# A change to a kernel

A Trainium2 kernel in raw Bass. Each change is traced through the code before it is run; then its result is given, and at the end why.

## The inputs

From the reference program:

~~~python
D_MODEL = 1024
BATCH = 1
SEQ = 512
DEPTH = 2
DEC_BATCH = 8
DEC_SEQ = 1
PAST_LEN = 1024
PAGE_SIZE = 128
HEAD_DIM = 64
D_MIX = D_MODEL
SB_HEADS = D_MIX // (4 * HEAD_DIM)
RET_HEADS = D_MIX // (4 * HEAD_DIM)
NSA_HEADS = D_MIX // (2 * HEAD_DIM)
NSA_KV = NSA_HEADS // 4
NSA_REP = NSA_HEADS // NSA_KV
D_SB = SB_HEADS * HEAD_DIM
D_RET = RET_HEADS * HEAD_DIM
D_NSA = NSA_HEADS * HEAD_DIM
D_NSA_KV = NSA_KV * HEAD_DIM
D_FF = 4 * D_MODEL
ROPE_THETA = 500000.0
ROT_DIM = HEAD_DIM // 4
RET_THETA = 10000.0
RET_CHUNK = 128
Q_BLOCK = 128
BLK_CMP = 32
BLK_SEL = 64
TOP_N = 16
WINDOW = 512
FORCE_SCORE = 1.0e4
NEG = -1.0e30
EPS = 1e-6
kernel_name = 'hymba_style_sb_retention_nsa_decoder_step'
~~~

The reference program's inputs, by name, type and shape:

~~~text
x_prompt: float32 [1, 512, 1024]
x_sample: float32 [8, 1, 1024]
cache_sb_k: float32 [2, 80, 128, 4, 64]
cache_sb_v: float32 [2, 80, 128, 4, 64]
cache_cmp_k: float32 [2, 80, 128, 2, 64]
cache_cmp_v: float32 [2, 80, 128, 2, 64]
cache_slc_k: float32 [2, 80, 128, 2, 64]
cache_slc_v: float32 [2, 80, 128, 2, 64]
state_win_k: float32 [2, 8, 512, 2, 64]
state_win_v: float32 [2, 8, 512, 2, 64]
state_ret: float32 [2, 8, 4, 64, 64]
page_table: int32 [8, 8]
norm1_g: float32 [2, 1024]
w_in: float32 [2, 1024, 3096]
nsa_q_norm: float32 [2, 64]
nsa_k_norm: float32 [2, 3, 64]
cmp_pos_k: float32 [2, 32, 64]
cmp_pos_v: float32 [2, 32, 64]
cmp_w_k: float32 [2, 64, 64]
cmp_w_v: float32 [2, 64, 64]
w_out: float32 [2, 1024, 1024]
norm2_g: float32 [2, 1024]
w_up: float32 [2, 1024, 4096]
w_down: float32 [2, 4096, 1024]
~~~

## The kernel

This version passes the check below. Parts that the changes do not touch are left out, as marked.

~~~python
import math
from contextlib import ExitStack
import numpy as np
import concourse.bass as bass
from concourse import mybir
F32 = mybir.dt.float32
BF16 = mybir.dt.bfloat16
I32 = mybir.dt.int32
ALU = mybir.AluOpType
ACT = mybir.ActivationFunctionType
AXX = mybir.AxisListType.X
P = 128
# ... lines 13 to 16 left out
HD = 64
# ... lines 18 to 22 left out
WIN = 512
N_IN = 3096
SB_Q, SB_K, SB_V = 0, 256, 512
R_Q, R_K, R_V, R_G = 768, 1024, 1280, 1536
N_Q, C_K, C_V, S_K, S_V, W_K, W_V, N_G = 1792, 2304, 2432, 2560, 2688, 2816, 2944, 3072
T_SBQ, T_SBK, T_RQ, T_RK, T_NQ, T_SK, T_WK = 0, 2, 4, 6, 8, 12, 13
PACK = {0: 0, 1: 512, 3: 896, 2: 1024}
PACKED = 1280
IT_WIN, IT_KW, IT_K, IT_VW, IT_V, IT_WO, IT_UP, IT_DN, N_ITEMS = 0, 6, 7, 15, 16, 24, 26, 34, 42
CHUNKS = (3, 4, 5, 6, 1, 2, 0)
SLOTS = 3
SLOT = 4096
# ... lines 35 to 41 stand in the diff
for _n, _w in CONST_COLS:
    CONST_AT[_n] = (_at, _w)
    _at += _w
N_CONST = _at
N_KEEP = CONST_AT["sb_neg"][0]
def shape_constants():
    c = np.zeros((P, N_CONST), np.float32)
    def put(name, a):
        s, w = CONST_AT[name]
        c[:, s:s + w] = np.asarray(a, np.float32).reshape(P, w)
    i = np.arange(P)
    put("ident", np.eye(P))
    put("neg_suffix", -(i[:, None] >= i[None, :]).astype(np.float32))
    put("neg_later", -(i[:, None] > i[None, :]).astype(np.float32))
    put("neg_ones", -np.ones((P, P)))
    put("sb_mask", i[:, None] < i[None, :])
    put("ret_mask", i[:, None] <= i[None, :])
    put("sb_neg", np.where(i[:, None] < i[None, :], 0.0, NEG))
    put("nsa_neg", np.where(i[None, :] <= i[:, None], 0.0, NEG))
    pos = np.concatenate([np.arange(SEQ).reshape(4, P), np.full((1, P), PAST)]).astype(np.float32)
    for half, theta, cn, sn in ((32, 10000.0, "cos_r", "sin_r"), (8, 500000.0, "cos_n", "sin_n")):
        inv = np.exp(np.float32(-math.log(theta)) * np.arange(half, dtype=np.float32) / np.float32(half))
        ang = (pos[:, :, None] * inv.astype(np.float32)).astype(np.float32).transpose(1, 0, 2)
        put(cn, np.cos(ang))
        put(sn, np.sin(ang))
    lg = np.log1p(-np.exp2(-5.0 - np.arange(4)))
    dec = np.zeros((P, TILES, 8))
    for t in range(4):
        j = (t * P + i)[:, None]
        dec[:, t, 0:4] = np.exp(j * lg)
        dec[:, t, 4:8] = np.exp(-j * lg) / 8.0
    dec[:, 4, 0:4] = 1.0
    dec[:, 4, 4:8] = 1.0 / 8.0
    put("decay", dec)
    put("gam_last", np.broadcast_to(np.exp((SEQ - 1) * lg), (P, 4)))
    put("gam_one", np.exp(lg)[2 * np.arange(2)[None, :] + i[:, None] // 64])
    put("blk_ind", i[:, None] // 32 == np.arange(4)[None, :])
    put("blk_ind32", i[:, None] // 4 == np.arange(32)[None, :])
    put("sub_row", (i % 16)[:, None])
    put("grp", (i[:, None] // 4 == np.arange(64)[None, :] // 4))
# ... lines 82 to 87 stand in the diff
    q = np.arange(4)[None, :, None] * P + i[:, None, None]
    put("cmp_neg", np.where((np.arange(16)[None, None, :] + 1) * 32 - 1 <= q, 0.0, NEG))
    return c
def build(nc, ins, outs, consts):
    with ExitStack() as ctx:
# ... lines 93 to 97 left out
class Decoder:
    def __init__(self, nc, ctx, ins, outs, consts):
        self.nc, self.ctx, self.ins, self.outs, self.consts = nc, ctx, ins, outs, consts
# ... lines 101 to 104 left out
        self.tt = sb("tt", [P, 14, TOK])
        self.ring = sb("ring", [P, SLOTS, SLOT])
        self.cst = sb("cst", [P, N_KEEP])
        self.ident_b = sb("ident_b", [P, P], BF16)
        self.sb_neg_b = sb("sb_neg_b", [P, P], BF16)
        self.nsa_neg_b = sb("nsa_neg_b", [P, P], BF16)
        self.cmp_neg_b = sb("cmp_neg_b", [P, 64], BF16)
# ... lines 112 to 125 left out
        self.small = sb("small", [P, 104])
# ... lines 127 to 129 left out
        self.scr = sb("scr", [P, 3200])
# ... lines 131 to 133 left out
        self.ps = ctx.enter_context(nc.psum_tensor("ps", [P, 8, 512], F32))
        self.psf = self.ps[:].rearrange("p b n -> p (b n)")
        self.proj = self.big[:, 0:TILES * N_IN].rearrange("p (t n) -> p t n", n=N_IN)
        self.spare = self.big[:, TILES * N_IN:]
# ... lines 138 to 150 left out
    def sb(self, name, shape, dt=F32):
        return self.ctx.enter_context(self.nc.sbuf_tensor(name, shape, dt))
    def sem(self, name):
        s = self.ctx.enter_context(self.nc.semaphore(name))
        self.layer_sems.append(s)
        return s
    def c(self, name):
        s, w = CONST_AT[name]
        return self.cst[:, s:s + w]
# ... lines 160 to 173 left out
    def issue_until(self, sp, l, last):
        while self.issued < min(last, N_ITEMS):
# ... lines 176 to 183 left out
            dst, a = self.slot(i), self.ins
            lay = bass.ds(l, 1)
            if i < IT_KW:
                c = [c for c in CHUNKS if c < 6][i]
                src = a["w_in"][lay, :, c * 512:(c + 1) * 512].rearrange("o (k p) n -> p (o k) n", p=P)
                sp.dma_start(dst.rearrange("p (k n) -> p k n", k=KD), src).then_inc(ready, 16)
            elif i in (IT_KW, IT_VW):
                w = a["state_win_k" if i == IT_KW else "state_win_v"][lay]
                src = w.rearrange("o b (p j) g d -> p (o b) (j g d)", p=P)
                sp.dma_start(dst.rearrange("p (b n) -> p b n", b=NB), src).then_inc(ready, 16)
# ... lines 194 to 201 left out
            elif i < IT_DN:
                c = i - IT_UP
                src = a["w_up"][lay, :, c * 512:(c + 1) * 512].rearrange("o (k p) n -> p (o k) n", p=P)
                sp.dma_start(dst.rearrange("p (k n) -> p k n", k=KD), src).then_inc(ready, 16)
# ... lines 206 to 240 left out
    def setup(self):
# ... lines 242 to 244 left out
        with nc.Block() as block:
# ... lines 246 to 259 left out
            def _(dve):
# ... lines 261 to 265 left out
                dve.tensor_copy(self.ident_b[:], self.c("ident"))
# ... lines 267 to 269 left out
                dve.tensor_copy(self.cmp_neg_b[:], stage[:, 256:320]).then_inc(zeroed, 1)
# ... lines 271 to 289 left out
        def link(instr):
            n[0] += 1
            instr.then_inc(chain, 1)
            eng.wait_ge(chain, n[0])
# ... lines 294 to 299 left out
    def norm(self, name, gain, first=False):
# ... lines 301 to 305 left out
        scaled, turned, copied = (self.sem(name + s) for s in ("_scaled", "_turned", "_copied"))
        with nc.Block() as block:
            if first:
                @block.sync
                def _(sp):
# ... lines 311 to 328 left out
                    with nc.allow_non_contiguous_dma("small gains"):
                        for dst, src in loads:
                            sp.dma_start(dst, src).then_inc(self.small_ready, 16)
# ... lines 332 to 334 left out
                    for kv in "kv":
                        src = a[f"state_win_{kv}"][lay, :, 1:WIN].rearrange("o b w g d -> (o b) (w g d)")
                        dst = o[f"s_win_{kv}"][lay, :, 0:WIN - 1].rearrange("o b w g d -> (o b) (w g d)")
                        sp.dma_start(dst, src).then_inc(self.shift_done, 16)
                    sp.wait_ge(self.small_ready, self.n_small)
            @block.scalar
            def _(act):
# ... lines 342 to 351 left out
                act.activation(r, r, ACT.Exp, scale=-0.5).then_inc(root, 1)
            @block.vector
            def _(dve):
# ... lines 355 to 359 left out
                dve.tensor_scalar(ss, ss, 1.0 / D, EPS, ALU.mult, ALU.add).then_inc(var_ready, 1)
# ... lines 361 to 364 left out
                for t in range(TILES + 1):
                    if t < TILES:
                        n = rows(t)
                        if t >= 2:
                            dve.wait_ge(turned, t - 1)
                        dve.tensor_scalar(xn[0:n, t % 2, :], x[0:n, t, :], r[0:n, t:t + 1], None, ALU.mult
                                          ).then_inc(scaled, 1)
                    if t >= 1:
                        s, n = t - 1, rows(t - 1)
                        dve.wait_ge(turned, s + 1)
# ... lines 375 to 380 left out
            def _(pe):
                ident = self.c("ident")
                for t in range(TILES):
# ... lines 384 to 390 left out
                    ins.then_inc(turned, 1)
# ... lines 392 to 400 left out
    def project(self):
        nc, l, pj = self.nc, self.l, self.proj
        mm_done, out_ready = self.sem("proj_mm"), self.sem("proj_out")
        turned, t_copied = self.sem("qk_turned"), self.sem("qk_copied")
# ... lines 405 to 423 left out
        with nc.Block() as block:
# ... lines 425 to 428 left out
            def _(pe):
                ident = self.c("ident")
                v = 0
                def turn(t, blocks):
# ... lines 433 to 439 left out
                    ins.then_inc(turned, 1)
# ... lines 441 to 468 left out
            def _(act):
                v = 0
                def copy_turned(t, dst, nblk, scaled):
                    nonlocal v
                    n = rows(t)
                    act.wait_ge(turned, v + 1)
# ... lines 475 to 483 left out
                for i, c in enumerate(CHUNKS):
# ... lines 485 to 499 left out
                    if c == 6:
# ... lines 501 to 509 left out
                        act.activation(rs, rs, ACT.Exp, scale=-0.5).then_inc(root, 1)
# ... lines 511 to 519 left out
            def _(dve):
# ... lines 521 to 534 left out
                dve.tensor_scalar(ms, ms, 1.0 / HD, EPS, ALU.mult, ALU.add).then_inc(var_ready, 1)
# ... lines 536 to 584 left out
    def store_heads(self, sp):
        o, l, pj = self.outs, self.l, self.proj
        lay = bass.ds(l, 1)
        for name, c0, w in (("sb_k", SB_K, 256), ("sb_v", SB_V, 256), ("cmp_k", C_K, P), ("cmp_v", C_V, P),
                            ("slc_k", S_K, P), ("slc_v", S_V, P), ("win_k", W_K, P), ("win_v", W_V, P)):
            dst = o["p_" + name][lay].rearrange("o b (t p) h d -> p (o b t) (h d)", p=P)
            sp.dma_start(dst, pj[:, 0:4, c0:c0 + w]).then_inc(self.outputs_done, 16)
            if name.startswith("win"):
                dst = o["s_" + name][lay, :, WIN - 1:WIN].rearrange("o b w h d -> (o b w) (h d)")
            else:
                dst = o["s_" + name][lay].rearrange("o b s h d -> (o b s) (h d)")
            sp.dma_start(dst, pj[0:NB, 4, c0:c0 + w]).then_inc(self.outputs_done, 16)
    def stick_breaking_and_retention(self):
        nc, pj, o, a = self.nc, self.proj, self.outs, self.ins
        lay = bass.ds(self.l, 1)
        s_ready, copied, masked, pv_done = (self.sem(s) for s in ("ret_inner", "ret_copied", "ret_masked", "ret_pv"))
        st_mm, st_ready, var_ready, root = (self.sem(s) for s in ("ret_state_mm", "ret_state", "ret_var", "ret_root"))
        cleared, built, v_stored, v_read, st_new, o_mm, o_copied, o_stored, o_read, s_var_ready, s_root = (
# ... lines 603 to 606 left out
        sb_o_read, o_taken = self.sem("sb_out_read"), self.sem("ret_out_read")
# ... lines 608 to 610 left out
        lbuf, wbuf, ibuf = (self.xt[:, i * PACKED:(i + 1) * PACKED] for i in range(3))
        ebuf = self.scr[:, 0:PACKED]
# ... lines 613 to 616 left out
        mu, var, r, tmp = (self.small[:, 16 * i:16 * i + 16] for i in range(4))
# ... lines 618 to 622 left out
        s_sq = slot[0:NB, 3328:3584]
        s_mu, s_var, s_r, s_tmp = (self.small[0:NB, 64 + 4 * i:68 + 4 * i] for i in range(4))
        s_v = nc.dram_tensor("scratch_ret_v", [NB, 256], F32, kind="Internal").ap()
        s_o = nc.dram_tensor("scratch_ret_o", [32, HD], F32, kind="Internal").ap()
        s_g = nc.dram_tensor("scratch_gates", [NB, 24], F32, kind="Internal").ap()
        self.s_q = nc.dram_tensor("scratch_sb_q", [NB, 256], F32, kind="Internal").ap()
# ... lines 629 to 635 stand in the diff
                def scores(z, t_k, t_q, h):
                    p0 = (h % 2) * HD
                    for jb in (0, 1, 3, 2):
                        n = SEQ - jb * P
                        ins = pe.matmul(z[:, PACK[jb]:PACK[jb] + n],
                                        self.tt[p0:p0 + HD, t_k + h // 2, jb * P:(jb + 1) * P],
                                        self.tt[p0:p0 + HD, t_q + h // 2, jb * P:SEQ],
                                        start=(jb != 3), stop=True, skip_group_check=True)
                    return ins
                def products(bank, weights, v0, h):
                    for qb in range(4):
                        for jb in range(qb + 1):
                            a0 = PACK[jb] + (qb - jb) * P
                            ins = pe.matmul(out_of(bank, h, qb), weights[:, a0:a0 + P],
                                            pj[:, jb, v0 + h * HD:v0 + (h + 1) * HD],
                                            start=(jb == 0), stop=(jb == qb), skip_group_check=True)
                    return ins
                def sb_products(h):
                    if h >= 1:
                        pe.wait_ge(sb_o_read, h)
                    products(6, wbuf, SB_V, h).then_inc(sb_done, 1)
                for h in range(4):
                    if h >= 1:
                        pe.wait_ge(w_ready, h)
                    scores(sb_z, T_SBK, T_SBQ, h).then_inc(z_ready, 1)
                    if h >= 1:
                        pe.wait_ge(copied, h)
# ... lines 663 to 672 stand in the diff
                        pe.matmul(sb_z[:, a0:a0 + P], self.ident_b[:], self.sb_neg_b[:], start=False, stop=True,
                                  skip_group_check=True)
                        ins = pe.matmul(sb_z[:, a0:a0 + SEQ - jb * P], self.c("neg_suffix"),
                                        lbuf[:, a0:a0 + SEQ - jb * P], start=False, stop=True, skip_group_check=True)
                        for j2 in range(jb + 1, 4):
                            ins = pe.matmul(sb_z[:, a0 + (j2 - jb) * P:a0 + SEQ - jb * P], self.c("neg_ones"),
# ... lines 679 to 684 stand in the diff
                        ins = pe.matmul(self.ps[0:HD, 3, h * HD:(h + 1) * HD],
                                        pj[:, t, R_K + h * HD:R_K + (h + 1) * HD],
                                        pj[:, t, R_V + h * HD:R_V + (h + 1) * HD], start=(t == 0), stop=(t == 3),
                                        skip_group_check=True)
                ins.then_inc(st_mm, 1)
# ... lines 690 to 697 left out
                for i in range(8):
                    ins = pe.matmul(self.ps[:, 5, 4 * i:4 * i + 4], kw[:, i, :], self.c("blk_ind"), start=True,
                                    stop=True, skip_group_check=True)
                ins.then_inc(pooled, 1)
                pe.wait_ge(w_ready, 4)
                sb_products(3)
                pe.wait_ge(p_copied, 1)
# ... lines 705 to 710 stand in the diff
                    act.wait_ge(sb_done, h + 1)
                    act.activation(pj[:, 0:4, SB_Q + h * HD:SB_Q + (h + 1) * HD],
                                   self.ps[:, 6, (h % 2) * 256:(h % 2 + 1) * 256].rearrange("p (q d) -> p q d", q=4),
                                   ACT.Copy).then_inc(sb_o_read, 1)
                for h in range(4):
# ... lines 716 to 720 left out
                    act.activation(ebuf, ebuf, ACT.Exp, scale=-1.0).then_inc(e_ready, 1)
                    act.wait_ge(e_ready, h + 1)
                    act.activation(ebuf, ebuf, ACT.Ln, bias=1.0).then_inc(ln_ready, 1)
                    act.wait_ge(s_ready, h + 1)
                    if h >= 1:
                        act.wait_ge(pv_done, h)
                    act.activation(ibuf, ret_z, ACT.Copy).then_inc(copied, 1)
# ... lines 728 to 730 left out
                    act.activation(wbuf, sb_z, ACT.Exp).then_inc(w_ready, 1)
# ... lines 732 to 734 left out
                act.activation(r, r, ACT.Exp, scale=-0.5).then_inc(root, 1)
                take_sb_output(3)
                act.wait_ge(s_var_ready, 1)
                act.activation(s_r, s_var, ACT.Ln).then_inc(s_root, 1)
                act.wait_ge(s_root, 1)
                act.activation(s_r, s_r, ACT.Exp, scale=-0.5).then_inc(s_root, 1)
            @block.vector
            def _(dve):
                link = self.linker(dve, "ret_dve_chain")
                for i in range(8):
                    kv, t = divmod(i, 4)
                    src = pj[:, t, (C_K, C_V)[kv]:(C_K, C_V)[kv] + P].rearrange("p (g d) -> p g d", g=2)
                    pos = (self.pos_k, self.pos_v)[kv][:].unsqueeze(1).broadcast_to([P, 2, HD])
                    ins = dve.tensor_tensor(kw[:, i, :].rearrange("p (g d) -> p g d", g=2), src, pos, ALU.mult)
                ins.then_inc(weighted, 1)
                def sample_states():
                    dve.wait_ge(v_read, 48)
                    kt = self.tt[:, T_RK:T_RK + 2, SEQ:TOK].rearrange("p x b -> p b x").unsqueeze(3).broadcast_to(
# ... lines 753 to 755 left out
                    for x in range(2):
                        ins = dve.scalar_tensor_tensor(out=st[:, :, x, :], in0=st[:, :, x, :],
                                                       scalar=self.c("gam_one")[:, x:x + 1], in1=vb[:, :, x, :],
                                                       op0=ALU.mult, op1=ALU.add)
                    ins.then_inc(st_new, 1)
                def blocks_masked(buf, mask):
                    for jb in range(4):
                        d = buf[:, PACK[jb]:PACK[jb] + P]
                        ins = dve.tensor_tensor(d, d, self.c(mask), ALU.mult)
                    return ins
                for h in range(4):
# ... lines 767 to 769 left out
                    link(dve.scalar_tensor_tensor(out=lbuf, in0=sb_z, scalar=0.0, in1=ebuf, op0=ALU.max,
                                                  op1=ALU.add))
                    blocks_masked(lbuf, "sb_mask").then_inc(l_ready, 1)
                    dve.wait_ge(copied, h + 1)
                    blocks_masked(ibuf, "ret_mask").then_inc(masked, 1)
                    if h == 1:
                        sample_states()
                    dve.wait_ge(pv_done, h + 1)
                    dve.tensor_copy(
                        sq.rearrange("p (t h) d -> p t h d", t=4)[:, :, h, :],
                        self.ps[:, 7, (h % 2) * 256:(h % 2 + 1) * 256].rearrange("p (q d) -> p q d", q=4)
                        ).then_inc(o_taken, 1)
                    dve.wait_ge(o_taken, h + 1)
                    link(dve.tensor_reduce(mu.rearrange("p (t h) -> p t h", t=4)[:, :, h],
                                           sq.rearrange("p (t h) d -> p t h d", t=4)[:, :, h, :], AXX, ALU.add))
                link(dve.tensor_scalar(mu, mu, 1.0 / HD, None, ALU.mult))
                link(dve.tensor_tensor(sq, sq, mu.unsqueeze(2).broadcast_to([P, 16, HD]), ALU.subtract))
# ... lines 787 to 791 left out
                link(dve.tensor_reduce(var, sq, AXX, ALU.add))
                dve.tensor_scalar(var, var, 1.0 / HD, EPS, ALU.mult, ALU.add).then_inc(var_ready, 1)
# ... lines 794 to 796 left out
                dve.tensor_tensor(state.rearrange("p (h e) -> p h e", h=4),
                                  self.ps[0:HD, 3, 0:256].rearrange("p (h e) -> p h e", h=4),
                                  self.c("gam_last")[0:HD].unsqueeze(2).broadcast_to([HD, 4, HD]), ALU.mult
                                  ).then_inc(st_ready, 1)
                dve.wait_ge(root, 2)
                self.refine_rsqrt(dve, link, r, var, tmp)
                link(dve.tensor_tensor(xc, xc, r.rearrange("p (t h) -> p t h", t=4).unsqueeze(3).broadcast_to(
                    [P, 4, 4, HD]), ALU.mult))
                link(dve.tensor_tensor(pj[:, 0:4, R_Q:R_Q + 256], pj[:, 0:4, R_Q:R_Q + 256],
# ... lines 806 to 812 stand in the diff
                link(dve.tensor_reduce(s_mu, ov, AXX, ALU.add))
                link(dve.tensor_scalar(s_mu, s_mu, 1.0 / HD, None, ALU.mult))
                link(dve.tensor_tensor(ov, ov, s_mu.unsqueeze(2).broadcast_to([NB, 4, HD]), ALU.subtract))
                link(dve.tensor_tensor(s_sq, orow, orow, ALU.mult))
                link(dve.tensor_reduce(s_var, sv, AXX, ALU.add))
                dve.tensor_scalar(s_var, s_var, 1.0 / HD, EPS, ALU.mult, ALU.add).then_inc(s_var_ready, 1)
                dve.wait_ge(s_root, 2)
                self.refine_rsqrt(dve, link, s_r, s_var, s_tmp)
                link(dve.tensor_tensor(ov, ov, s_r.unsqueeze(2).broadcast_to([NB, 4, HD]), ALU.mult))
                link(dve.tensor_tensor(pj[0:NB, 4, R_Q:R_Q + 256], orow, pj[0:NB, 4, R_G:R_G + 256], ALU.mult))
            @block.sync
            def _(sp):
# ... lines 825 to 827 left out
                sp.dma_start(s_v, pj[0:NB, 4, R_V:R_V + 256]).then_inc(v_stored, 16)
# ... lines 829 to 841 left out
                dst = o["s_ret"][lay].rearrange("o b (x h) d e -> (h d) (o b) x e", h=2)
                for x in range(2):
                    sp.dma_start(dst[:, :, x, :], st[:, :, x, :]).then_inc(self.outputs_done, 16)
# ... lines 845 to 847 left out
                sp.dma_start(orow, s_o.rearrange("(b h) d -> b (h d)", b=NB)).then_inc(o_read, 16)
                sp.wait_ge(st_ready, 1)
                dst = o["p_ret"][lay].rearrange("o b h d e -> d (o b h) e")
                sp.dma_start(dst, state.rearrange("p (h e) -> p h e", h=4)).then_inc(self.outputs_done, 16)
                self.n_out += 48
                sp.wait_ge(o_read, 16)
                sp.wait_ge(self.outputs_done, self.n_out)
            @block.gpsimd
            def _(pool):
                pool.memset(self.q_wide[:], 0.0).then_inc(cleared, 1)
                pool.wait_ge(cleared, 1)
                for g in range(2):
# ... lines 860 to 862 left out
                    for x in range(2):
                        dst = self.q_wide[p, x * 256:x * 256 + 288].rearrange("p (b y) -> p b y", y=36)[:, :, 2 * x + g]
# ... lines 865 to 897 left out
    def prompt_sparse(self):
        pj = self.proj
        qk_done, nmax_ready, exp_done, turned = (self.sem(s) for s in ("ns_qk", "ns_negmax", "ns_exp", "ns_turned"))
        copied = [self.sem("ns_copied_dve"), self.sem("ns_copied_act")]
        pv_done, o_read = self.sem("ns_pv"), self.sem("ns_o_read")
        prob = [self.xt[:, 0:512], self.xt[:, 512:1024]]
        pt = [self.xt[:, 1024:1536], self.xt[:, 1536:2048]]
        otmp = self.xt[:, 2048:2560]
# ... lines 906 to 958 stand in the diff
                    ins.then_inc(pv_done, 1)
                yield
        def copy_probs(eng, w):
            qt, br, _ = units[w]
# ... lines 963 to 970 stand in the diff
                eng.activation(dst, src, ACT.Copy).then_inc(copied[1], 1)
        def act_steps(act):
# ... lines 973 to 986 stand in the diff
        def dve_steps(dve):
            link = self.linker(dve, "ns_dve_chain")
            for u in range(U + 2):
                if u < U:
                    qt, br, h = units[u]
# ... lines 992 to 1005 stand in the diff
                    if br == 0 and qt == 0:
                        link(dve.tensor_scalar(wgt, wgt, self.c("cmp_any"), None, ALU.mult))
                    link(dve.tensor_tensor(wgt, wgt, gate, ALU.mult))
                    dve.wait_ge(pv_done, w + 1)
                    acc = pj[:, qt, N_Q:N_Q + 512].rearrange("p (r g d) -> p g r d", r=4, g=2)
                    src = self.ps[:, 3, :].rearrange("p (g r d) -> p g r d", g=2, r=4)
                    wb = wgt.rearrange("p (g r) -> p g r", g=2).unsqueeze(3).broadcast_to([P, 2, 4, HD])
                    ot = otmp.rearrange("p (g r d) -> p g r d", g=2, r=4)
                    if br == 0:
                        dve.tensor_tensor(acc, src, wb, ALU.mult).then_inc(o_read, 1)
                        dve.wait_ge(o_read, grp + 1)
                    else:
                        dve.tensor_tensor(ot, src, wb, ALU.mult).then_inc(o_read, 1)
                        dve.wait_ge(o_read, grp + 1)
                        link(dve.tensor_tensor(acc, acc, ot, ALU.add))
                yield
        return {"pe": pe_steps, "act": act_steps, "dve": dve_steps}
    def sample_cached(self):
        l, pj, ident = self.l, self.proj, self.c("ident")
        sem = self.sem
        turned, scored, pooled = sem("sk_turned"), sem("sk_scored"), sem("sk_pooled")
# ... lines 1027 to 1048 left out
        scr = self.scr
# ... lines 1050 to 1053 left out
        R = NB * 8
# ... lines 1055 to 1059 left out
        masked = scr[0:R, 2048:2304]
# ... lines 1061 to 1081 left out
        units = []
# ... lines 1083 to 1091 left out
        U = len(units)
        def key_copied(u):
            return copied[u % 2], u // 2 + 1
        def pe_steps(pe):
            for u in range(U + 1):
                if u < U:
# ... lines 1098 to 1103 left out
                    ins.then_inc(turned, 1)
                if u == 1:
                    pe.wait_ge(q_built, 1)
                if u >= 1:
# ... lines 1108 to 1110 left out
                    pe.matmul(self.ps[0:R, bank, :], q_slc[:, b, :], kt[w % 2], start=(b == 0), stop=(b == NB - 1),
                              skip_group_check=True).then_inc(scored, 1)
                    if pool_b is not None:
# ... lines 1114 to 1116 left out
                        pe.matmul(self.ps[:, 6, pool_b * 32:(pool_b + 1) * 32], kw_sum, self.c("blk_ind32"),
                                  start=True, stop=True, skip_group_check=True).then_inc(pooled, 1)
                yield
            pe.wait_ge(pool_copied, 1)
            pe.matmul(self.ps[:, 6, 256:512], self.phi_k[:], plk, start=True, stop=True,
                      skip_group_check=True).then_inc(mapped, 1)
# ... lines 1123 to 1134 left out
            pe.matmul(self.ps[0:R, 6, 0:16], self.c("grp")[0:R], imp, start=True, stop=True,
                      skip_group_check=True).then_inc(imp_mm, 1)
# ... lines 1137 to 1175 left out
            for b in range(NB):
                for j in range(4):
                    ins = pe.matmul(out_nsa(b, 8), pt_win[:, j * 64 + b * 8:j * 64 + b * 8 + 8],
                                    w[:, (b * 4 + j) * P:(b * 4 + j + 1) * P], start=False, stop=False,
                                    skip_group_check=True)
# ... lines 1181 to 1184 left out
            for step in range(2 * NB + 2):
                b, part = divmod(step, 2)
                half = b // 4 - 1
                if b % 4 == 0 and half >= 0 and part == 0:
                    pe.wait_ge(v_pool_copied, half + 1)
                    pe.matmul(self.ps[:, 7, 0:P], plv[half], self.phi_v[:], start=True, stop=True,
                              skip_group_check=True).then_inc(v_mapped, 1)
# ... lines 1192 to 1197 left out
                if b < NB:
                    self.wait_item(pe, IT_V + b, (0, 1))
                    w = self.slot(IT_V + b)
                    for i in range(4 * part, 4 * part + 4):
                        pe.matmul(out_sb(b, 4), w_sb[:, i * 32 + b * 4:i * 32 + b * 4 + 4],
                                  w[:, i * 256:(i + 1) * 256], start=False, stop=False, skip_group_check=True)
                        ins = pe.matmul(out_nsa(b, 8), pt_slc[:, i * 64 + b * 8:i * 64 + b * 8 + 8],
                                        w[:, 2048 + i * P:2048 + (i + 1) * P], start=False, stop=False,
                                        skip_group_check=True)
                    if part == 1:
# ... lines 1208 to 1211 left out
                        pe.matmul(self.ps[:, 6, b * 32:(b + 1) * 32], vw_sum, self.c("blk_ind32"), start=True,
                                  stop=True, skip_group_check=True).then_inc(v_pooled, 1)
# ... lines 1214 to 1225 left out
        def copy_keys(eng, u):
            eng.wait_ge(turned, u + 1)
# ... lines 1228 to 1233 left out
        def sum_products(dve, b, half):
            dve.wait_ge(multiplied, 2 * b + half + 1)
            dst = z.rearrange("p (i b h) -> p i b h", i=8, b=NB)[:, 4 * half:4 * half + 4, b, :]
            dve.tensor_reduce(dst, prod[half].rearrange("p (i h d) -> p i h d", i=4, h=4), AXX, ALU.add
                              ).then_inc(z_read, 1)
        def dve_steps(dve):
# ... lines 1240 to 1264 left out
            dve.wait_ge(scored, U)
# ... lines 1266 to 1296 left out
            dve.tensor_reduce(imp, pcmp.rearrange("p (n c) -> p n c", c=2), AXX, ALU.add).then_inc(c_norm, 1)
# ... lines 1298 to 1310 left out
            link(dve.tensor_tensor(t16[:, 1:16], t16[:, 1:16], self.c("blk_idx")[0:R, 1:16], ALU.mult))
            link(dve.tensor_reduce(sm(7), t16[:, 1:16], AXX, ALU.max))
            link(dve.tensor_scalar(pen, self.c("blk_idx")[0:R], sm(7), NEG, ALU.is_equal, ALU.mult))
# ... lines 1314 to 1321 left out
            dve.tensor_tensor(z, z, cum, ALU.add).then_inc(cum_added, 1)
# ... lines 1323 to 1331 left out
            dve.tensor_scalar(d_win, ident[0:R, 0:R], pwin[:, 512:513], None, ALU.mult).then_inc(p_ready, 1)
# ... lines 1333 to 1358 left out
            own_head = self.c("own_head").unsqueeze(2).broadcast_to([P, 6, HD])
# ... lines 1360 to 1369 left out
        def act_steps(act):
# ... lines 1371 to 1375 left out
            act.wait_ge(scored, U)
# ... lines 1377 to 1379 left out
            act.activation(esb, esb, ACT.Exp, scale=-1.0).then_inc(e_r, 1)
            yield
            act.wait_ge(e_r, 1)
            act.activation(esb, esb, ACT.Ln, bias=1.0).then_inc(ln_r, 1)
            act.wait_ge(cmax, 1)
            act.activation(pcmp, pcmp, ACT.Exp, bias=sm(1), accum_out=sm(5)).then_inc(cexp, 1)
            yield
            act.wait_ge(w_max, 1)
            act.activation(pwin, pwin, ACT.Exp, bias=sm(3), accum_out=sm(11)).then_inc(w_exp, 1)
            yield
            act.wait_ge(s_max, 1)
            act.activation(pslc, pslc, ACT.Exp, bias=sm(9), accum_out=sm(14)).then_inc(s_exp, 1)
            yield
            act.wait_ge(cum_added, 1)
            act.activation(w_sb, z, ACT.Exp).then_inc(w_r, 1)
# ... lines 1395 to 1446 left out
    def output_projection(self):
        nc, l, pj = self.nc, self.l, self.proj
        turned, t_copied, mm_done, added, s_placed = (
# ... lines 1450 to 1453 left out
        with nc.Block() as block:
# ... lines 1455 to 1459 left out
            def _(pe):
                ident = self.c("ident")
                for t in range(4):
# ... lines 1463 to 1467 left out
                    ins.then_inc(turned, 1)
# ... lines 1469 to 1472 left out
                ins.then_inc(turned, 1)
# ... lines 1474 to 1493 left out
            def _(act):
                for t in range(4):
                    act.wait_ge(turned, t + 1)
# ... lines 1497 to 1500 left out
                act.wait_ge(turned, 5)
# ... lines 1502 to 1505 left out
            def _(dve):
                for n in range(2):
                    for t in range(TILES):
# ... lines 1509 to 1511 left out
                        dve.tensor_tensor(x, x, self.ps[0:m, 4 + u % 4, :], ALU.add).then_inc(added, 1)
# ... lines 1513 to 1551 left out
    def mlp_down(self):
        nc, l = self.nc, self.l
        part, f_done, copied, turned, added = (self.sem(s) for s in ("dn_part", "dn_features", "dn_copied",
# ... lines 1555 to 1558 left out
        with nc.Block() as block:
# ... lines 1560 to 1563 left out
            def _(pe):
                for n in range(2):
                    for q in range(4):
# ... lines 1567 to 1569 left out
                        for f in range(4):
                            if n == 1 and q == 0:
                                pe.wait_ge(added, f + 1)
                            for half in range(2):
                                for k in range(8):
                                    ins = pe.matmul(self.ps[:, 2 * f + half, 0:H], w[:, k, f * P:(f + 1) * P],
                                                    self.hid[:, q * 8 + k, half * H:(half + 1) * H],
                                                    start=(q == 0 and k == 0), stop=(q == 3 and k == 7),
                                                    skip_group_check=True)
# ... lines 1579 to 1581 left out
                    for f in range(4):
                        pe.wait_ge(copied, 4 * n + f + 1)
                        for t in range(TILES):
                            dst = self.ps[0:rows(t), 2 * f + t // 4, (t % 4) * P:(t % 4 + 1) * P]
                            ins = pe.transpose(dst, self.xtv[:, 4 * n + f, cols(t)], self.c("ident"))
                        ins.then_inc(turned, 1)
# ... lines 1588 to 1598 left out
            def _(dve):
                for u in range(8):
                    f = u % 4
                    dve.wait_ge(turned, u + 1)
# ... lines 1603 to 1605 left out
                    dve.tensor_tensor(x, x, self.ps[0:NB, 2 * f + 1, 0:P], ALU.add).then_inc(added, 1)
# ... lines 1607 to 1623 left out
    arrays, ins, outs = {}, {}, {}
# ... lines 1625 to 1627 left out
        ins[name] = nc.dram_tensor(f"in_{name}", a.shape, _mybir.dt.from_np(a.dtype), kind="ExternalInput").ap()
# ... lines 1629 to 1631 left out
    for name, shape in _OUTS:
# ... lines 1633 to 1636 left out
~~~

## The check

Each version is built for the chip and then run in the instruction-level simulator with its race detector on. The run must end, and the outputs must be finite and agree with the reference within bounds. A version can fail by a data race, a semaphore race, a deadlock, NaN or inf, wrong values, a read of memory that it has not written, or a refusal by the build. The simulator fills memory that was never written with NaN and refuses most reads of bytes that still belong to an earlier tile. The race detector takes semaphore waits and drains, with what follows from them, as order. Queue order serves between TensorE's matmuls and transposes, except in the row-tile case below; on another engine it does not order a compute instruction's write after an earlier compute instruction's read, whatever the distance. It also counts as data races, when nothing orders them, two engines on one PSUM bank and 32-partition quadrant, reads included; two matmuls from different row tiles of one tiling mode into one bank and quadrant; and two Pool instructions in which different Q7 cores both read or both write the same 16 partitions, the cores being counted from each operand's start partition. A wait on an engine's compute instruction covers its earlier compute instructions. Most reads of SBUF or PSUM bytes last written under another tensor's name are refused, padding included.

## Change 1, to the kernel above

~~~diff
--- before.py
+++ after.py
@@ -35,7 +35,7 @@
 CONST_COLS = [("ident", 128), ("neg_suffix", 128), ("neg_later", 128), ("neg_ones", 128), ("sb_mask", 128), ("ret_mask", 128),
               ("cos_r", TILES * 32), ("sin_r", TILES * 32), ("cos_n", TILES * 8), ("sin_n", TILES * 8),
               ("decay", TILES * 8), ("gam_last", 4), ("gam_one", 2), ("blk_ind", 4), ("blk_ind32", 32), ("sub_row", 1), ("grp", 64),
-              ("seq_ind", 8), ("blk_idx", 16), ("cmp_any", 1), ("own_head", 6), ("pick_head", 16),
+              ("seq_ind", 8), ("blk_idx", 16), ("cmp_any", 1), ("own_head", 6), ("own_row", 8), ("pick_head", 16),
               ("sb_neg", 128), ("nsa_neg", 128), ("cmp_neg", 64)]
 CONST_AT = {}
 _at = 0
@@ -82,6 +82,7 @@
     put("seq_ind", i[:, None] // 8 == np.arange(8)[None, :])
     put("blk_idx", np.broadcast_to(np.arange(16), (P, 16)))
     put("cmp_any", (i >= 31)[:, None])
+    put("own_row", i[:, None] // 16 == np.arange(8))
     put("own_head", np.concatenate([i[:, None] % 32 == np.arange(4), i[:, None] % 32 // 4 == np.arange(2)], axis=1))
     put("pick_head", (i[:, None] // 32 == np.arange(16) % 4) & (i[:, None] % 4 == np.arange(16) // 4)
         & (i[:, None] % 32 < 8))
@@ -629,7 +630,10 @@
         kw = self.spare[:, 0:1024].rearrange("p (i n) -> p i n", i=8)
         pl = self.spare[:, 1024:1056]
         self.kcmp_t = self.scr[:, 2912:2928]
-        self.vcmp = self.scr[0:16, 3072:3200]
+        vcmp = self.scr[0:16, 3072:3200]
+        repeat = self.spare[0:16, 512:640]
+        self.v_diag = self.spare[:, 0:512]
+        v_taken, repeated = self.sem("cp_v_taken"), self.sem("cp_repeated")
         with nc.Block() as block:
             @block.tensor
             def _(pe):
@@ -663,10 +667,6 @@
                     scores(ret_z, T_RK, T_RQ, h).then_inc(s_ready, 1)
                     if h >= 1:
                         sb_products(h - 1)
-                    pe.wait_ge(masked, h + 1)
-                    if h >= 1:
-                        pe.wait_ge(o_taken, h)
-                    products(7, ibuf, R_V, h).then_inc(pv_done, 1)
                     pe.wait_ge(l_ready, h + 1)
                     for jb in range(4):
                         a0 = PACK[jb]
@@ -679,6 +679,10 @@
                                             lbuf[:, PACK[j2]:PACK[j2] + SEQ - j2 * P], start=False, stop=True,
                                             skip_group_check=True)
                     ins.then_inc(cum_ready, 1)
+                    pe.wait_ge(masked, h + 1)
+                    if h >= 1:
+                        pe.wait_ge(o_taken, h)
+                    products(7, ibuf, R_V, h).then_inc(pv_done, 1)
                 pe.wait_ge(copied, 4)
                 for h in range(4):
                     for t in range(4):
@@ -705,6 +709,8 @@
                 pe.matmul(self.ps[:, 0, 0:16], self.phi_k[:], pl[:, 0:16], start=True, stop=True)
                 pe.matmul(self.ps[0:16, 1, 0:P], pl[:, 16:32], self.phi_v[:], start=True, stop=True
                           ).then_inc(mapped, 1)
+                pe.wait_ge(v_taken, 1)
+                pe.matmul(self.ps[:, 5, 0:P], repeat, vcmp, start=True, stop=True).then_inc(repeated, 1)
             @block.scalar
             def _(act):
                 def take_sb_output(h):
@@ -806,7 +812,15 @@
                                        pj[:, 0:4, R_G:R_G + 256], ALU.mult))
                 dve.wait_ge(mapped, 1)
                 dve.tensor_copy(self.kcmp_t, self.ps[:, 0, 0:16])
-                dve.tensor_copy(self.vcmp, self.ps[0:16, 1, 0:P])
+                dve.tensor_copy(repeat.rearrange("p (h j) -> p h j", h=8),
+                                self.c("ident")[0:16, 0:16].unsqueeze(1).broadcast_to([16, 8, 16]))
+                dve.tensor_copy(vcmp, self.ps[0:16, 1, 0:P]).then_inc(v_taken, 1)
+                dve.wait_ge(repeated, 1)
+                dve.tensor_tensor(
+                    self.v_diag.rearrange("p (g r d) -> p g r d", g=2, r=4),
+                    self.ps[:, 5, 0:P].rearrange("p (g d) -> p g d", g=2).unsqueeze(2).broadcast_to([P, 2, 4, HD]),
+                    self.c("own_row").rearrange("p (g r) -> p g r", g=2).unsqueeze(3).broadcast_to([P, 2, 4, HD]),
+                    ALU.mult)
                 dve.wait_ge(o_read, 16)
                 ov = orow.rearrange("p (h d) -> p h d", h=4)
                 sv = s_sq.rearrange("p (h d) -> p h d", h=4)
@@ -906,53 +920,62 @@
         nmax = [self.small[:, 0:1], self.small[:, 1:2]]
         rsum = [self.small[:, 8:16], self.small[:, 16:24]]
         wgt = self.small[:, 24:32]
-        units = [(qt, br, h) for qt in (3, 2, 1, 0) for br in range(3) for h in range(8)]
+        max8 = self.small[:, 80:88]
+        units, group, closes = [], [], []
+        for qt in (3, 2, 1, 0):
+            for br in range(3):
+                heads = (None,) if br == 0 else range(8)
+                group += [group[-1] + 1 if group else 0] * len(heads)
+                units += [(qt, br, h) for h in heads]
+                closes += [h in (None, 7) for h in heads]
         U = len(units)
-        nkeys = lambda qt, br: 16 if br == 0 else (qt + 1) * P
         def copied_of(u):
             return copied[u % 2], u // 2 + 1
         def pe_steps(pe):
             for u in range(U + 2):
                 if u < U:
                     qt, br, h = units[u]
-                    g, r, nk = h // 4, h % 4, nkeys(qt, br)
                     s = self.ps[:, u % 2, :]
-                    if br == 0:
-                        mask = self.cmp_neg_b[:, qt * 16:qt * 16 + 16]
-                        keys = self.kcmp_t[g * HD:(g + 1) * HD, :]
-                    else:
-                        mask = self.nsa_neg_b[:]
-                        keys = self.tt[g * HD:(g + 1) * HD, (T_SK, T_WK)[br - 1], 0:nk]
+                    query = lambda h: self.tt[h // 4 * HD:(h // 4 + 1) * HD, T_NQ + h % 4, qt * P:(qt + 1) * P]
                     if u >= 2:
                         pe.wait_ge(exp_done, u - 1)
-                    pe.matmul(s[:, nk - mask.shape[1]:nk], self.ident_b[:], mask, start=True, stop=True,
-                              skip_group_check=True)
-                    pe.matmul(s[:, 0:nk], self.tt[g * HD:(g + 1) * HD, T_NQ + r, qt * P:(qt + 1) * P], keys,
-                              start=False, stop=True, skip_group_check=True).then_inc(qk_done, 1)
+                    if br == 0:
+                        mask = self.cmp_neg_b[:, qt * 16:qt * 16 + 16].unsqueeze(1).broadcast_to([P, 8, 16])
+                        pe.matmul(s[:, 0:P], self.ident_b[:], mask, start=True, stop=True, skip_group_check=True)
+                        for head in range(8):
+                            ins = pe.matmul(s[:, head * 16:(head + 1) * 16], query(head),
+                                            self.kcmp_t[head // 4 * HD:(head // 4 + 1) * HD, :], start=False,
+                                            stop=True, skip_group_check=True)
+                    else:
+                        nk, p0 = (qt + 1) * P, h // 4 * HD
+                        pe.matmul(s[:, nk - P:nk], self.ident_b[:], self.nsa_neg_b[:], start=True, stop=True,
+                                  skip_group_check=True)
+                        ins = pe.matmul(s[:, 0:nk], query(h), self.tt[p0:p0 + HD, (T_SK, T_WK)[br - 1], 0:nk],
+                                        start=False, stop=True, skip_group_check=True)
+                    ins.then_inc(qk_done, 1)
                 if 1 <= u <= U:
                     w = u - 1
                     qt, br, h = units[w]
                     pe.wait_ge(exp_done, w + 1)
                     if w >= 1:
                         pe.wait_ge(*copied_of(w - 1))
-                    k = 16 if br == 0 else P
                     for b in range(1 if br == 0 else qt + 1):
-                        ins = pe.transpose(self.ps[0:k, 2, b * P:(b + 1) * P], prob[w % 2][:, b * P:b * P + k],
+                        ins = pe.transpose(self.ps[:, 2, b * P:(b + 1) * P], prob[w % 2][:, b * P:(b + 1) * P],
                                            self.c("ident"))
                     ins.then_inc(turned, 1)
                 if u >= 2:
                     w = u - 2
                     qt, br, h = units[w]
-                    g, grp = h // 4, w // 8
+                    grp = group[w]
                     pe.wait_ge(*copied_of(w))
-                    if h == 0 and grp >= 1:
+                    if h in (None, 0) and grp >= 1:
                         pe.wait_ge(o_read, grp)
-                    out = self.ps[:, 3, h * HD:(h + 1) * HD]
                     if br == 0:
-                        ins = pe.matmul(out, pt[w % 2][0:16, 0:P], self.vcmp[:, g * HD:(g + 1) * HD], start=True,
-                                        stop=True, skip_group_check=True)
+                        ins = pe.matmul(self.ps[:, 3, :], pt[w % 2][:, 0:P], self.v_diag, start=True, stop=True,
+                                        skip_group_check=True)
                     else:
-                        v0 = (S_V, W_V)[br - 1] + g * HD
+                        out = self.ps[:, 3, h * HD:(h + 1) * HD]
+                        v0 = (S_V, W_V)[br - 1] + h // 4 * HD
                         for b in range(qt + 1):
                             ins = pe.matmul(out, pt[w % 2][:, b * P:(b + 1) * P], pj[:, b, v0:v0 + HD],
                                             start=(b == 0), stop=(b == qt), skip_group_check=True)
@@ -963,8 +986,8 @@
             eng.wait_ge(turned, w + 1)
             if w >= 2:
                 eng.wait_ge(pv_done, w - 1)
-            k, n = (16, P) if br == 0 else (P, (qt + 1) * P)
-            dst, src = pt[w % 2][0:k, 0:n], self.ps[0:k, 2, 0:n]
+            n = P if br == 0 else (qt + 1) * P
+            dst, src = pt[w % 2][:, 0:n], self.ps[:, 2, 0:n]
             if w % 2 == 0:
                 eng.tensor_copy(dst, src).then_inc(copied[0], 1)
             else:
@@ -973,14 +996,17 @@
             for u in range(U + 2):
                 if u < U:
                     qt, br, h = units[u]
-                    nk, grp = nkeys(qt, br), u // 8
+                    nk, grp = (qt + 1) * P, group[u]
                     act.wait_ge(nmax_ready, u + 1)
                     if u >= 2:
                         act.wait_ge(turned, u - 1)
-                    if h == 0 and grp >= 2:
-                        act.wait_ge(o_read, grp - 1)
-                    act.activation(prob[u % 2][:, 0:nk], self.ps[:, u % 2, 0:nk], ACT.Exp, bias=nmax[u % 2],
-                                   accum_out=rsum[grp % 2][:, h:h + 1]).then_inc(exp_done, 1)
+                    if br == 0:
+                        act.activation(prob[u % 2][:, 0:P], prob[u % 2][:, 0:P], ACT.Exp).then_inc(exp_done, 1)
+                    else:
+                        if h == 0 and grp >= 2:
+                            act.wait_ge(o_read, grp - 1)
+                        act.activation(prob[u % 2][:, 0:nk], self.ps[:, u % 2, 0:nk], ACT.Exp, bias=nmax[u % 2],
+                                       accum_out=rsum[grp % 2][:, h:h + 1]).then_inc(exp_done, 1)
                 if 1 <= u <= U and (u - 1) % 2 == 1:
                     copy_probs(act, u - 1)
                 yield
@@ -992,14 +1018,28 @@
                     dve.wait_ge(qk_done, u + 1)
                     if u >= 2:
                         dve.wait_ge(exp_done, u - 1)
-                    link(dve.tensor_reduce(nmax[u % 2], self.ps[:, u % 2, 0:nkeys(qt, br)], AXX, ALU.max))
-                    dve.tensor_scalar(nmax[u % 2], nmax[u % 2], -1.0, None, ALU.mult).then_inc(nmax_ready, 1)
+                    if br == 0:
+                        src = self.ps[:, u % 2, 0:P].rearrange("p (h n) -> p h n", h=8)
+                        link(dve.tensor_reduce(max8, src, AXX, ALU.max))
+                        if u >= 2:
+                            dve.wait_ge(turned, u - 1)
+                        dve.tensor_tensor(prob[u % 2][:, 0:P].rearrange("p (h n) -> p h n", h=8), src,
+                                          max8.unsqueeze(2).broadcast_to([P, 8, 16]), ALU.subtract
+                                          ).then_inc(nmax_ready, 1)
+                    else:
+                        link(dve.tensor_reduce(nmax[u % 2], self.ps[:, u % 2, 0:(qt + 1) * P], AXX, ALU.max))
+                        dve.tensor_scalar(nmax[u % 2], nmax[u % 2], -1.0, None, ALU.mult).then_inc(nmax_ready, 1)
+                if 1 <= u <= U and units[u - 1][1] == 0:
+                    dve.wait_ge(exp_done, u)
+                    link(dve.tensor_reduce(rsum[group[u - 1] % 2],
+                                           prob[(u - 1) % 2][:, 0:P].rearrange("p (h n) -> p h n", h=8), AXX,
+                                           ALU.add))
                 if 1 <= u <= U and (u - 1) % 2 == 0:
                     copy_probs(dve, u - 1)
-                if u >= 2 and (u - 2) % 8 == 7:
+                if u >= 2 and closes[u - 2]:
                     w = u - 2
                     qt, br, _ = units[w]
-                    grp = w // 8
+                    grp = group[w]
                     gate = self.gates[:, qt, :].rearrange("p (h c) -> p h c", c=3)[:, :, br]
                     dve.wait_ge(exp_done, w + 1)
                     link(dve.reciprocal(wgt, rsum[grp % 2]))
~~~

### Trace

1. Hunks in order.
   - `CONST_COLS` and `put("own_row", ...)`: 8 new columns before `sb_neg`, so `N_KEEP` grows by 8 floats (32 bytes per partition).
   - Names: `vcmp` becomes local (scr[0:16, 3072:3200]); `repeat` is spare[0:16, 512:640]; `self.v_diag` is spare[:, 0:512]; new semaphores `v_taken` and `repeated`.
   - PE head loop: the `masked`/`o_taken` waits and `products(7, ...)` move behind `cum_ready`.
   - PE tail: a matmul into bank 5, columns 0:128, after `v_taken`.
   - DVE: writes of `repeat`, `vcmp` and `v_diag`.
   - `prompt_sparse`: `units`, `group` and `closes`; compressed-branch scores for 8 heads in one bank; 128-wide transposes; one product with `v_diag`; ACT exp in place; DVE max, subtract and sum.

2. Constants. `i[:, None] // 16 == np.arange(8)` is [128, 8], which fits `reshape(P, w)`. The offsets of `sb_neg` and later names move together, and the visible staging read `stage[:, 256:320]` is relative to the part behind `N_KEEP`. Growth is 32 bytes. Closed.

3. Does the moved `products` deadlock? For h = 0, PE gives `z_ready` 1 and `s_ready` 1, then waits `l_ready` 1. ACT goes through exp and Ln, giving `ln_ready`, and DVE then writes `lbuf` and gives `l_ready`. ACT's `copied` 1 needs only `s_ready` 1. DVE's `masked` 1 needs `copied` 1. PE then passes `masked` 1 and gives `pv_done` 1. For h = 1 ACT needs `pv_done` 1, already given; h = 3 repeats this with `pv_done` 3. No cycle shows in the printed waits.

4. Can the cumulative matmuls now overlap ACT's read of `ret_z`? The definition of `ret_z` is left out. `sb_z` is 1280 columns with pieces at 0, 512, 896 and 1024 so that none crosses a 2 KiB bank, and the same `PACK` serves `ret_z`. Piece 0 is 512 wide, which forces a bank-aligned base. Two such areas do not share a bank. `lbuf` for the next head is rewritten after DVE's `dve.wait_ge(pv_done, h + 1)`, now behind the cumulative reads in PE order. Closed.

5. `repeat` and `v_diag` lie on `kw` (spare columns 0:1024). PE's `kw` reads precede the matmul that increments `mapped`, and DVE waits `mapped` before writing. `repeat` is written before `vcmp`, whose `v_taken` covers both. `repeat[k, h*16+j] = I[k, j]`, so bank 5 row h*16+j is vcmp row j. Multiplying by `own_row` leaves head (g r) only on its 16 rows. `v_diag` reads one PSUM operand, which the vector engine may. The old pooled data in bank 5 has been taken at `p_copied` 1, which PE waits on. Whether left-out code reuses spare columns 0:512 before the prompt units cannot be seen. No fault shows.

6. Units: per qt, one compressed unit, 8 selected and 8 window units, so 17, with U = 68. Unit 0 is group 0, 1-8 group 1, 9-16 group 2, 17 group 3; unit 67 closes group 11. `closes` marks 0, 8, 16, 17 and so on, and `o_read` counts one per group, so `grp + 1` holds.

7. Compressed scores at u = 0, bank 0. First comes `pe.matmul(s[:, 0:P], self.ident_b[:], mask, start=True, ...)`, with 128 contraction rows. The mask has a zero-step middle dimension; 8 x 16 = 128 columns match. Then, for head 0 to 7, `pe.matmul(s[:, head * 16:(head + 1) * 16], query(head), self.kcmp_t[head // 4 * HD:...], start=False, ...)`. Accumulation is sound as far as bits go: `start=True` on the mask sets bits on all 128 columns, and each head adds.

8. Which row tiles do these eight matmuls use? `query(head)` is `self.tt[h // 4 * HD:(h // 4 + 1) * HD, ...]`. Heads 0-3 start at partition 0, heads 4-7 at partition 64, each with 64 contraction rows. The Trainium skill (TensorE: Matmul & The Clock Gate) says the row part of the tile position comes from where the operands start in SBUF, and that matmuls on distinct row groups run concurrently. Head 3 is thus on rows 0-63 and head 4 on rows 64-127, in one tiling mode.

9. Do heads 3 and 4 share a bank and quadrant? Outputs are `s[:, 48:64]` and `s[:, 64:80]`, with `s = self.ps[:, u % 2, :]`. Both write 128 partitions of bank 0, hence all four quadrants. The columns are disjoint, but the Trainium skill (PSUM — Partial Sum Buffer) says two TensorE writes from different row tiles of one mode into one bank and quadrant collide, and that software must synchronise them.

10. Is there any order between them? The loop holds only `pe.matmul` calls; the sole increment is `ins.then_inc(qk_done, 1)` after head 7, and the only wait, `exp_done`, sits before the mask and only for u >= 2. Queue order does not serve across row tiles. The mask matmul uses 128 rows, another mode, and stands before head 0, not between 3 and 4. Nothing orders head 3 before head 4.

11. Was this pair ordered before? In the old units heads 3 and 4 lay in consecutive units, in banks 1 and 0. Head 2 and head 4 shared a bank, but `pe.wait_ge(exp_done, u - 1)` stood between them, and that exp followed the earlier `qk_done`. The change removes this separation. In the stick-breaking part, `p0 = (h % 2) * HD` also alternates, but `w_ready` and `copied` separate the heads. The fault is new and recurs at u = 0, 17, 34 and 51.

12. Remaining code. For u = 17, DVE waits `exp_done` 16 and `turned` 16 before overwriting prob[1], last read by the transpose of unit 15. ACT's in-place exp waits `nmax_ready` 18, behind the subtract. The sum at u = 18 waits `exp_done` 18 and writes rsum[1], whose group 1 was finished at u = 10. `max8` at small 80:88 starts just past `s_tmp` (76:80). PE's transpose at 128 columns reads what ACT wrote, and `pt` takes all 128 rows. The product with `v_diag` is 512 columns, one bank. PE at u = 2 waits `exp_done` 1, and none of these waits closes a cycle.

13. Weighing. The zero-step moving operand is the only shape a builder might question, but its element count matches. Unseen reuse of the spare area stays open. The row-tile pair is certain on every schedule, in the first compressed unit of layer 0. The forecast is a data race: heads 0-3 against heads 4-7 writing one PSUM bank from different row tiles.

Verdict before the run: it fails with a data race (chance of passing: 4 in 100).

### Result

The version failed with a data race.

~~~text
PsumBankConflict: PSUM bank conflict (core 0): PE WRITE(ps) and the earlier PE WRITE(ps) both use PSUM bank 0, partitions 0-31, and nothing orders them: the earlier instruction is PE instruction #606 and engine PE is only synchronized with PE instructions through #601. PSUM collision: two Tensor Engine matmuls from different row tiles (stationary operands at SBUF partitions 0 and 64, tiling mode 64x128) write the same PSUM bank quadrant (partitions 0-127 and 0-127) without ordering. The PE array runs different row tiles of one tiling mode concurrently; on trn2 this is NRT error 1004 (PSUM_COLLISION) at 4 or more fp32 columns per matmul and silently wrong sums at 1-2 columns.
Prior Instruction I-1969 :  PE Matmult out=[dt.float32@ps_set+48:[[4096, 128], [1, 16]]] in=[dt.float32@scr_set+2912:[[3200, 64], [1, 16]], dt.float32@tt_set+6104:[[7280, 64], [1, 128]]] start_tensor_calc=False stop_tensor_calc=True tile_size=(64, 128) tile_position=(0, 0) 
Current Instruction I-1970 :  PE Matmult out=[dt.float32@ps_set+64:[[4096, 128], [1, 16]]] in=[dt.float32@scr_set+207712:[[3200, 64], [1, 16]], dt.float32@tt_set+470464:[[7280, 64], [1, 128]]] start_tensor_calc=False stop_tensor_calc=True tile_size=(64, 128) tile_position=(64, 0) 
~~~

## Trying a fix

Steps 8 to 10 found this: the message's writes at ps+48 and ps+64 are heads 3 and 4, from tile positions (0, 0) and (64, 0), in bank 0. Head 4 has to wait for head 3's completion; one wait per compressed unit keeps the packed bank.

~~~diff
--- before.py
+++ after.py
@@ -915,4 +915,5 @@
         copied = [self.sem("ns_copied_dve"), self.sem("ns_copied_act")]
         pv_done, o_read = self.sem("ns_pv"), self.sem("ns_o_read")
+        half_done = self.sem("ns_half")
         prob = [self.xt[:, 0:512], self.xt[:, 512:1024]]
         pt = [self.xt[:, 1024:1536], self.xt[:, 1536:2048]]
@@ -947,4 +948,7 @@
                                             self.kcmp_t[head // 4 * HD:(head // 4 + 1) * HD, :], start=False,
                                             stop=True, skip_group_check=True)
+                            if head == 3:
+                                ins.then_inc(half_done, 1)
+                                pe.wait_ge(half_done, 4 - qt)
                     else:
                         nk, p0 = (qt + 1) * P, h // 4 * HD
~~~

The wait covers heads 0 to 3 before head 4 starts, and qt runs 3, 2, 1, 0, so the counts 1 to 4 match one increment per compressed unit. PE waits only on its own earlier matmul, so no cycle arises. The new semaphore joins layer_sems like the others. What remains is the semaphore total and a hidden second fault, above all left-out code that reuses the spare columns of v_diag or small columns 80:88. Chance of passing: 85 in 100.

The patched version passed the check.

The run confirms that one wait between heads 3 and 4 ends the conflict and closes no cycle; the patched version was not run on a chip. It cures the fault: heads 0-3 complete before head 4 starts, in each compressed unit. What it gives up is the overlap of the two row tiles inside a unit, which one shared bank does not allow. The fixed counts 1 to 4 assume that left-out code clears `half_done` between layers.

## Why change 1 failed

The deciding rule is that different row tiles of one tiling mode may not write one PSUM bank and quadrant without order, even where their columns are disjoint. It is in the message and in the Trainium skill (PSUM — Partial Sum Buffer). Before the change, units of the same bank were parted by `pe.wait_ge(exp_done, u - 1)`.

The fault is real on a chip: at 16 columns the skill page and the message both give error 1004.

The trace in hindsight. Steps 8 to 10 decided it, and step 11 rightly named the old protection. The recount holds: U = 68, group 11 last, compressed units at u = 0, 17, 34 and 51.

Step 4 inferred the base of `ret_z`, whose definition is left out, from the piece widths in `PACK`, and step 5 took on trust that `p_copied` marks bank 5 as read. The build's acceptance of the zero-step mask operand, left open in step 13, is settled: the failing run got past it and the patched version keeps it. The patched version also keeps `v_diag` and `repeat` in the spare area, so that doubt closes for the simulator.

To carry over. When per-head matmuls that waits kept apart are batched into one PSUM bank, list each one's operand start partition: different row tiles of one tiling mode into the same bank and quadrant need a wait or an explicit drain between them.
